# A hybrid decoder layer with recurrence, compressed attention and gated feed-forward

A Trainium2 kernel in Tile, and a series of changes to it. Each change is traced through the code, then its result is given.

The kernel normalises 512 tokens, projects them, runs a chunked recurrence and an attention branch, projects back with a residual, and then runs a gated feed-forward block. The operands of the projections and of the feed-forward are split into a high and a low part, and `mm3` sums three PE products into PSUM. The feed-forward walks 11 quarters of 256 hidden units; per quarter, `Weights` loads blocks of `w_gate` and `w_up`, forms the sums T1 to T4, and seven block products replace eight. SBUF tiles come from one pool whose tags have fixed slot counts, such as four for `L`, three for `t2` and two each for `whi` and `wlo`. Data dependencies and slot releases order the engines, and `tc.issue_after` adds issue-order edges on single engines.

## The inputs

The reference program's inputs, by name, type and shape:

~~~text
x: float32 [1, 512, 1024]
positions: int32 [1, 512]
norm_mix: float32 [1, 1024]
w_in: float32 [1, 1024, 3128]
mu_shift: float32 [1, 1824]
w0: float32 [1, 512]
w2: float32 [1, 64, 512]
a0: float32 [1, 512]
a2: float32 [1, 64, 512]
g2: float32 [1, 160, 512]
k_k: float32 [1, 512]
k_a: float32 [1, 512]
r_k: float32 [1, 8, 64]
lnx_w: float32 [1, 512]
lnx_b: float32 [1, 512]
pe_k: float32 [1, 32, 64]
wk1: float32 [1, 2048, 256]
bk1: float32 [1, 256]
wk2: float32 [1, 256, 64]
pe_v: float32 [1, 32, 64]
wv1: float32 [1, 2048, 256]
bv1: float32 [1, 256]
wv2: float32 [1, 256, 64]
w_out: float32 [1, 1024, 1024]
norm_ffn: float32 [1, 1024]
w_gate: float32 [1, 1024, 2816]
w_up: float32 [1, 1024, 2816]
w_down: float32 [1, 2816, 1024]
norm_final: float32 [1024]
~~~

## The kernel

This version passes the check below. Parts that the changes do not touch are left out, as marked.

~~~python
import math
from contextlib import ExitStack
import concourse.bass as bass
import concourse.tile as tile
from concourse import mybir
from concourse._compat import with_exitstack
F32 = mybir.dt.float32
F32R = mybir.dt.float32r
BF16 = mybir.dt.bfloat16
I32 = mybir.dt.int32
AF = mybir.ActivationFunctionType
OP = mybir.AluOpType
AX = mybir.AxisListType
PSUM = bass.MemoryType.PSUM
S, D = 512, 1024
NT, KB = S // 128, D // 128
RW, NW = 512, 512
RCOLS, INC = 1824, 3128
DFF = 2816
HD = 64
NCH = S // 64
EPS, LNX_EPS = 1e-6, 64e-5
MASK = -1e30
DECAY = math.exp(-0.5)
INV_FREQ = [1.0, 0.1939227432012558, 0.03760603070259094, 0.007292664609849453, 0.0014142135623842478,
            0.00027424818836152554, 5.3182957344688475e-05, 1.0313385246263351e-05]
TWO_PI = 6.283185
def turn_parts(n, bits=12):
    from fractions import Fraction
    pi = Fraction(314159265358979323846264338327950288419716939937510582097494459, 10 ** 62)
    rest, parts, unit = 1 / (2 * pi), [], Fraction(1, 2 ** 14)
    for _ in range(n):
        q = int(rest / unit)
        parts.append(float(q * unit))
        rest -= q * unit
        unit /= 2 ** bits
    return parts
@with_exitstack
def hybrid_layer(ctx: ExitStack, tc: tile.TileContext, x, positions, norm_mix, w_in, mu_shift, w0, w2, a0, a2,
                 g2, k_k, k_a, r_k, lnx_w, lnx_b, pe_k, wk1, bk1, wk2, pe_v, wv1, bv1, wv2, w_out, norm_ffn,
                 w_gate, w_up, w_down, norm_final, out):
    nc = tc.nc
    PE, DVE, ACT, POOL = nc.tensor, nc.vector, nc.scalar, nc.gpsimd
    sb = ctx.enter_context(tc.tile_pool(name="sb", bufs=1))
    pp = ctx.enter_context(tc.tile_pool(name="pp", bufs=1, space=PSUM))
    PS_BUFS = {"ra": 2, "rb": 1, "pj": 2, "s": 2, "o": 1}
    WARM = 10
    def ps(tag, shape=(128, 512), dtype=F32):
        return pp.tile(list(shape), dtype, name="ps_" + tag, tag=tag, bufs=PS_BUFS[tag])
    PAD = 64
    SB_BUFS = {"L": 4, "b8": 6, "t4": 4, "t2": 3, "wraw": 3, "whi": 2, "wlo": 2}
    def st(shape, tag, bufs=1, dtype=F32):
        return sb.tile(list(shape), dtype, name=tag, tag=tag, bufs=SB_BUFS.get(tag, bufs))
    xf = x.rearrange("b s d -> (b s) d")
    of = out.rearrange("b s d -> (b s) d")
    w_in, w_out, w_gate, w_up, w_down = (w.rearrange("l a b -> (l a) b") for w in (w_in, w_out, w_gate, w_up, w_down))
    def bcast_row(v):
        return bass.AP(tensor=v.tensor, offset=v.offset, ap=[[0, 128], [1, D]])
    def load(src, n):
        b = src.shape[0] // 128
        raw = st([128, 2048], "wraw")[:, 0:b * n].rearrange("p (k n) -> p k n", n=n)
        nc.sync.dma_start(raw, src.rearrange("(k p) n -> p k n", p=128))
        return raw
    kvw = RCOLS + NW
    ident = st([128, 128], "ident")
    POOL.memset(ident, 1.0)
    POOL.affine_select(ident, ident, pattern=[[1, 128]], compare_op=OP.is_equal, fill=0.0, base=0, channel_multiplier=-1)
    eps_t = st([128, 3], "eps")
    POOL.memset(eps_t[:, 0:1], EPS)
    POOL.memset(eps_t[:, 1:2], LNX_EPS)
    ACT.activation(eps_t[:, 2:3], eps_t[:, 0:1], AF.Sqrt)
    xt = st([128, NT, D], "L")
    gain = st([128, D], "t4")
    raw0 = st([128, 2048], "wraw").rearrange("p (k n) -> p k n", n=256)
    w0v = w_in[:, kvw:kvw + 256].rearrange("(k p) n -> p k n", p=128)
    for o in (0, 512):
        nc.sync.dma_start(xt[:, 0, o:o + 512], xf[0:128, o:o + 512])
    nc.sync.dma_start(gain, bcast_row(norm_mix))
    nc.sync.dma_start(raw0[:, 0:4], w0v[:, 0:4])
    nc.sync.dma_start(xt[:, 1], xf[128:256])
    nc.sync.dma_start(raw0[:, 4:8], w0v[:, 4:8])
    for t in range(2, NT):
        nc.sync.dma_start(xt[:, t], xf[t * 128:(t + 1) * 128])
    raw1 = load(w_in[:, 1536:1792], 256)
    scr = st([128, 520], "t2")
    rows, per, posf4 = scr[0:64, 0:128], scr[0:32, 128:256], scr[0:4, 256:384]
    posi = scr[0:4, 384:512].bitcast(I32)
    POOL.memset(rows, 0.0)
    row0 = {}
    at = 0
    for name, v, n in (("mu", mu_shift, 14), ("w0", w0, 4), ("a0", a0, 4), ("k_k", k_k, 4), ("k_a", k_a, 4),
                       ("r_k", r_k, 4), ("lnx_w", lnx_w, 4), ("lnx_b", lnx_b, 4), ("bk1", bk1, 2), ("bv1", bv1, 2)):
        row0[name] = at
        nc.sync.dma_start(rows[at:at + n, :], bass.AP(tensor=v.tensor, offset=v.offset, ap=[[128, n], [1, 128]]))
        at += n
        if name == "mu":
            nc.sync.dma_start(rows[at:at + 1, 0:32], bass.AP(tensor=v.tensor, offset=v.offset + 1792, ap=[[32, 1], [1, 32]]))
            at += 1
    nc.sync.dma_start(posi, positions.rearrange("b (t p) -> (b t) p", p=128))
    cm = st([128, 1024], "t4")
    wc2 = cm[:, 0:256].rearrange("p (a u d) -> p a u d", a=2, u=2)
    posci = st([64, 1], "posci", dtype=I32)
    POOL.memset(posci, 0)
    for g in range(2):
        nc.sync.dma_start(posci[g * 32:g * 32 + 31], bass.AP(tensor=positions.tensor, offset=positions.offset + 31,
                                                               ap=[[16, 31], [1, 1]]))
    for a, w in enumerate((pe_k, pe_v)):
        nc.sync.dma_start(per[a * 16:(a + 1) * 16], w.rearrange("l (j q) d -> (l j) (q d)", q=2))
    lora = st([128, RW], "lora")
    nc.sync.dma_start(lora[0:64], w2.rearrange("l a b -> (l a) b"))
    nc.sync.dma_start(lora[64:128], a2.rearrange("l a b -> (l a) b"))
# ... lines 112 to 117 left out
    for a, w in enumerate((wk2, wv2)):
        nc.sync.dma_start(wc2[:, a], w.rearrange("l (u p) d -> p (l u) d", p=128))
    def split(src, hi, lo, pool=False, lo_pool=False):
        if pool:
            POOL.tensor_copy(hi, src)
        else:
            ACT.activation(hi, src, AF.Copy)
        pool = pool or lo_pool
        (POOL if pool else DVE).tensor_sub(lo, src, hi.bitcast(F32))
    def parts(raw, tags=("whi", "wlo"), pool=False, lo_pool=False, off=0):
        b, n = raw.shape[1:]
        hi, lo = (st([128, 2048 + PAD], tag, 2, F32R) for tag in tags)
        v = [t[:, off:off + b * n].rearrange("p (k n) -> p k n", n=n) for t in (hi, lo)]
        with tc.high_priority():
            for k in range(0, b, max(b // 2, 1)):
                e = k + max(b // 2, 1)
                split(raw[:, k:e], v[0][:, k:e], v[1][:, k:e], pool, lo_pool)
        return v
    def weights(src, n):
        return parts(load(src, n))
    def mm3(o, lh, ll, rh, rl, start, stop):
        PE.matmul(o, lh, rh, start=start, stop=False)
        PE.matmul(o, lh, rl, start=False, stop=False)
        PE.matmul(o, ll, rh, start=False, stop=stop)
    last = {}
    def rstd_of(src, cut=()):
        junk = st([128, D], "t2", dtype=BF16)
        ss = st([128, 4], "ss", 4)
        bias = eps_t[:, 0:1]
        if len(cut) == 2:
            ACT.activation(junk[:, cut[0]], src[:, cut[0]], AF.Square, accum_out=ss[:, 3:4])
            DVE.tensor_scalar(ss[:, 3:4], ss[:, 3:4], 1.0 / D, EPS, op0=OP.mult, op1=OP.add)
            bias, junk, src = ss[:, 3:4], junk[:, cut[1]], src[:, cut[1]]
        ACT.activation(junk, src, AF.Square, accum_out=ss[:, 0:1])
        last["sq"] = ACT.activation(ss[:, 1:2], ss[:, 0:1], AF.Sqrt, scale=1.0 / D, bias=bias).ins
        DVE.reciprocal(ss[:, 2:3], ss[:, 1:2])
        return ss[:, 2:3]
    def norm_transposed(src, gain, hT, lT, halves=False):
        xn2 = st([128, 2, D], "b8")
        for t in range(NT):
            s = src(t)
            cut = (slice(0, 512), slice(512, D)) if halves and t == 0 else (slice(0, D),)
            r = rstd_of(s, cut)
            xn = xn2[:, t % 2]
            for c in cut:
                DVE.scalar_tensor_tensor(xn[:, c], s[:, c], r, gain[:, c], op0=OP.mult, op1=OP.mult)
            for k0 in range(0, KB, 4):
                p = ps("s")
                for k in range(4):
                    PE.transpose(p[:, k * 128:(k + 1) * 128], xn[:, (k0 + k) * 128:(k0 + k + 1) * 128], ident)
                pv = p.rearrange("p (k n) -> p k n", n=128)
                sl = slice(t * 128, (t + 1) * 128)
                split(pv, hT[:, k0:k0 + 4, sl], lT[:, k0:k0 + 4, sl])
            yield
    turn = [0]
    def pj():
        turn[0] += 1
        return ps(("pj", "ra")[turn[0] % 2])
    def proj_tile(w, c0, m=128):
        p = pj()
        for k in range(KB):
            mm3(p[0:m], w[0][:, k, c0:c0 + m], w[1][:, k, c0:c0 + m], xh[:, k], xl[:, k], k == 0, k == KB - 1)
        return p
    def proj_tok(w, t, m=1):
        n = w[0].shape[2]
        p = pj()
        for u in range(m):
            sl = slice((t + u) * 128, (t + u + 1) * 128)
            for k in range(KB):
                mm3(p[:, u * n:u * n + n], xh[:, k, sl], xl[:, k, sl], w[0][:, k], w[1][:, k], k == 0, k == KB - 1)
        return p[:, 0:m * n]
    def mix(p, j, o, m=128):
        tm = st([128, S + 1], "t2")
        DVE.memset(tm[0:m, 0:1], 0.0)
        ACT.activation(tm[0:m, 1:S + 1], p[0:m], AF.Copy, scale=cs[0:m, j:j + 1])
        DVE.scalar_tensor_tensor(o, p[0:m], omu[0:m, j:j + 1], tm[0:m, 0:S], op0=OP.mult, op1=OP.add)
    def rotate(o, src, tab, scale=1.0):
        m, tt, n = src.shape[0:3]
        ACT.activation(o, src, AF.Copy, scale=scale)
        ta, tb = (st([128, 8, 16], "rot", 2)[0:m, 0:tt * n].rearrange("p (t n) d -> p t n d", t=tt) for _ in range(2))
        cosv, sinv = (v[:, :, None, :].to_broadcast([m, tt, n, 16]) for v in tab)
        DVE.tensor_mul(ta, o[:, :, :, 0:16], cosv)
        for a in (0, 8):
            DVE.tensor_mul(tb[:, :, :, a:a + 8], o[:, :, :, 8 - a:16 - a], sinv[:, :, :, a:a + 8])
        DVE.tensor_add(o[:, :, :, 0:16], ta, tb)
    def ch(v):
        return v.rearrange("p (c t) -> p c t", t=64)
    identr = st([128, 128], "identr", dtype=F32R)
    ACT.activation(identr, ident, AF.Copy)
    idle = ps("o")
# ... lines 208 to 214 left out
    POOL.memset(ones2[64:128, 64:128], 1.0)
    negb = st([128, S], "negb", dtype=BF16)
    POOL.memset(negb, 0.0)
    POOL.affine_select(negb, negb, pattern=[[-1, S]], compare_op=OP.is_ge, fill=MASK, base=S - 128, channel_multiplier=1)
# ... lines 219 to 226 left out
    for q in range(4):
        h = amaskd[32 * q:32 * q + 32]
        POOL.affine_select(h, h, pattern=[[1, 64]], compare_op=OP.is_gt, fill=0.0, base=0, channel_multiplier=-1)
        if q % 2:
            POOL.memset(h[:, 32:64], 0.0)
    smask = st([128, S], "smask")
    POOL.memset(smask, 1.0)
    POOL.memset(smask.rearrange("p (c t) -> p c t", t=64)[:, :, 0], 0.0)
    cvalid = st([128, NT, 32], "cvalid", dtype=BF16)
    POOL.memset(cvalid, 1.0)
    POOL.affine_select(cvalid, cvalid, pattern=[[128, NT], [-16, 32]], compare_op=OP.is_ge, fill=0.0, base=-31, channel_multiplier=1)
    POOL.memset(cvalid[:, :, 31], 0.0)
    cneg = st([128, NT, 32], "cneg", dtype=BF16)
    DVE.tensor_scalar(cneg, cvalid, -MASK, MASK, op0=OP.mult, op1=OP.add)
    hidT = cm[:, 256:512].rearrange("p (a u n) -> p a u n", a=2, u=2)
# ... lines 242 to 245 left out
    for p in range(2):
        POOL.affine_select(epair[:, p], epair[:, p], pattern=[[-2, 64]], compare_op=OP.is_equal, fill=0.0, base=-p, channel_multiplier=1)
    xh = st([128, KB, S], "L", dtype=F32R)
    xl = st([128, KB, S], "L", dtype=F32R)
    norm = norm_transposed(lambda t: xt[:, t], gain, xh, xl, True)
    ctok = st([128, NT, 4, 64], "t4")
    for t in range(NT):
        next(norm)
        if t == 0:
            w0p = parts(raw0, off=8)
        ACT.activation(ctok[:, t].rearrange("p h d -> p (h d)"), proj_tok(w0p, t), AF.Copy)
    w1p = parts(raw1, lo_pool=True)
    pt = ps("s")
    PE.transpose(pt[:, 0:64], rows, ident[0:64, 0:64])
    cs = st([128, 64], "cs")
    DVE.tensor_copy(cs, pt[:, 0:64])
    PE.transpose(pt[:, 64:96], per, ident[0:32, 0:32])
    DVE.tensor_copy(cm[:, 640:672], pt[:, 64:96])
    def col(name, i):
        return cs[:, row0[name] + i:row0[name] + i + 1]
# ... lines 266 to 271 left out
    POOL.tensor_copy(posf4, posi)
    rsc = st([128, 13, 40], "t2")
    rsc = [rsc[:, i].rearrange("p (t f) -> p t f", f=8) for i in range(13)]
    ang = rsc[0]
# ... lines 276 to 279 left out
    DVE.tensor_copy(pos[:, 0:4], pt[:, 96:100])
    POOL.tensor_copy(pos[0:64, 4:5], posci)
    invf = rsc[10][:, 0]
    for j, f in enumerate(INV_FREQ):
# ... lines 284 to 291 left out
    def mod(v, magic):
        DVE.tensor_scalar(z_, v, magic, None, op0=OP.add)
        DVE.tensor_scalar(t_, z_, -magic, None, op0=OP.add)
        DVE.tensor_sub(v, v, t_)
    ONE = 1.5 * 2.0 ** 23
# ... lines 297 to 307 left out
    rope = st([128, 2, 5, 16], "rope")
    ACT.activation(sp, acc, AF.Sin, scale=TWO_PI)
    ACT.activation(cp, cosf, AF.Sin, scale=TWO_PI)
    for o in (0, 8):
        POOL.tensor_copy(rope[:, 0, :, o:o + 8], cp)
    POOL.tensor_scalar(rope[:, 1, :, 0:8], sp, -1.0, None, op0=OP.mult)
    POOL.tensor_copy(rope[:, 1, :, 8:16], sp)
    xk = st([128, 2, 2, 256], "t4")
    for a in range(2):
        p = ps("s", (128, 2, 256))
# ... lines 318 to 322 left out
    T = {"xk": xk}
# ... lines 324 to 389 left out
    def rsqrt(o, x):
        y, b = (st([128, 16], "rs", 3)[:, 0:x.shape[1]] for _ in range(2))
        DVE.tensor_scalar(b.bitcast(I32), x.bitcast(I32), 1, None, op0=OP.logical_shift_right)
        DVE.tensor_scalar(y.bitcast(I32), b.bitcast(I32), -1.0, 1597463007.0, op0=OP.mult, op1=OP.add)
        for n in range(3):
            DVE.tensor_mul(b, x, y)
            DVE.scalar_tensor_tensor(b, b, -0.5, y, op0=OP.mult, op1=OP.mult)
            DVE.scalar_tensor_tensor(o if n == 2 else y, b, 1.5, y, op0=OP.add, op1=OP.mult)
    def job_k(half):
        def f(w):
            if "rar" not in T:
                T["rar"] = st([128, 4, 2, S], "L")
            if half == 0:
                T["tb"] = st([128, 4, 2, S], "L")
                T["rk"] = st([128, 4, S], "b8")
                T["rb"] = st([128, 4, S], "b8")
            ep, em, ah, rk = T["ep"], T["em"], T["ah"], T["rk"]
            kx, sq, kn, tk = (T["tb"][:, n] for n in range(4))
            pair = slice(half * 2, half * 2 + 2)
            pr = ps("s", (128, 2, NT, 2))
            for j in range(2):
                i = half * 2 + j
                mix(proj_tile(w, j * 128), 4 + i, kx[:, j])
                ACT.activation(sq[:, j], kx[:, j], AF.Square, scale=col("k_k", i))
                for t in range(NT):
                    PE.matmul(pr[:, j, t], sq[:, j, t * 128:t * 128 + 128], ones2[:, 0:128:64], start=True, stop=True)
            rn = st([128, 16], "rn", 2)
            DVE.tensor_scalar(rn, pr.rearrange("p j t q -> p (j t q)"), 1e-24, None, op0=OP.max)
            rsqrt(rn, rn)
            rx = sq.rearrange("p j (t q d) -> p (j t q) d", t=NT, q=2)
            ACT.activation(rx, rn[:, :, None].to_broadcast([128, 4 * NT, 64]), AF.Copy)
            for j in range(2):
                i = half * 2 + j
                p = ps("rb")
                for t in range(NT):
                    PE.transpose(p[:, t * 128:t * 128 + 128], sq[:, j, t * 128:t * 128 + 128], ident)
                DVE.scalar_tensor_tensor(kn[:, j], kx[:, j], col("k_k", i), p, op0=OP.mult, op1=OP.mult)
                POOL.tensor_scalar(tk[:, j], ah[:, i], col("k_a", i), oka[:, i:i + 1], op0=OP.mult, op1=OP.add)
                DVE.tensor_mul(ch(T["rar"][:, i, 0]), ch(kn[:, j]), ep[:, i, :, 0:64])
            bt = sq
            DVE.scalar_tensor_tensor(bt, kn, -1.0, ah[:, pair], op0=OP.mult, op1=OP.mult)
            DVE.tensor_mul(T["rb"][:, pair], bt, em[:, pair])
            POOL.tensor_mul(tk, tk, kx)
            POOL.tensor_mul(rk[:, pair], tk, em[:, pair])
        return f
    def job_r(half):
        def f(w):
            if "rar" not in T:
                T["rar"] = st([128, 4, 2, S], "L")
            for j in range(2):
                i = half * 2 + j
                rx = st([128, S], "t2")
                mix(proj_tile(w, j * 128), i, rx)
                DVE.tensor_mul(ch(T["rar"][:, i, 1]), ch(rx), T["ep"][:, i, :, 1:65])
        return f
    INNER = ("s", "rb", "s", "o")
    ROWS = 6
# ... lines 447 to 466 left out
    def solve():
        abc = T["abc"] = st([128, NT, 8, 2, 64], "L")
        inner(0)
        blk = st([128, 32, 32], "t4")
        DVE.transpose(blk.rearrange("m s t -> m t s"), abc.rearrange("p t h a s -> p a s (t h)")[:, 0, 0:32])
        T["blk"] = blk
# ... lines 473 to 508 left out
    def solve3():
        rb = T["rb"]
        inner(1)
    def job_v(half):
        def f(w):
            if half == 0:
                T["rv"] = st([128, 4, S], "b8")
            for j in range(2):
                i = half * 2 + j
                mix(proj_tile(w, j * 128), 8 + i, T["rv"][:, i])
        return f
    def tok_pair(w, t):
        return proj_tok(w, t, 2).rearrange("p (t h d) -> p t h d", t=2, h=4)
    def tab_pair(t):
        return rope[:, 0, t:t + 2], rope[:, 1, t:t + 2]
    def job_vt(w):
        vp = st([128, 2, 1024], "b8")
        T["vtok"] = vp[:, 0].rearrange("p (t b g d) -> p t b g d", t=NT, b=2, g=2)
        T["pg"] = vp[:, 1].rearrange("p (c a i d) -> p c a i d", c=2, a=2, i=4)
        for t in (0, 2):
            rotate(T["vtok"][:, t:t + 2].rearrange("p t b g d -> p t (b g) d"), tok_pair(w, t), tab_pair(t))
# ... lines 530 to 559 left out
    def job_qs(half):
        def f(w):
            if half == 0:
                T["qtok"] = st([128, NT, 8, 64], "b8")
            for t in (0, 2):
                rotate(T["qtok"][:, t:t + 2, 4 * half:4 * half + 4], tok_pair(w, t), tab_pair(t), 0.125)
        return f
    def job_cmp1(a, half):
        def f(w):
            if half == 0:
                T["ph"] = ps("o")
            win = st([128, 8, 2, 2, 32], "t4", dtype=F32R)
            wf = st([128, 8, 2, 31], "t2")
            POOL.memset(win.bitcast(F32)[:, :, :, :, 31], 0.0)
            x0 = T["xk"][:, a, :, half * 8:half * 8 + 1]
            xv = bass.AP(tensor=x0.tensor, offset=x0.offset, ap=[list(x0.ap[0]), [1, 8], [256, 2], [8, 31]])
            DVE.tensor_add(wf, xv, pet[:, a, half * 8:half * 8 + 8, None, None].to_broadcast([128, 8, 2, 31]))
            ACT.activation(win[:, :, 0, :, 0:31], wf, AF.Copy)
            DVE.tensor_sub(win[:, :, 1, :, 0:31], wf, win[:, :, 0, :, 0:31].bitcast(F32))
            for j in range(8):
                for x in range(2):
                    PE.matmul(T["ph"][:, 0:256], win[:, j].rearrange("p x g n -> p (x g n)"), w[x][:, j],
                              start=half + j + x == 0, stop=half * 8 + j + x == 16)
            if half == 1:
                ACT.activation(hs, T["ph"][:, 0:256], AF.Copy)
        return f
    def hidden(a, b1):
        for u in range(2):
            p = ps("s")
            PE.matmul(p[:, 0:64], hs[:, u * 128:u * 128 + 128], ident2, start=True, stop=True)
            sg = st([128, 64], "rot", 2)
            ACT.activation(sg, p[:, 0:64], AF.Exp, scale=-1.0, bias=nb1[:, a * 2 + u:a * 2 + u + 1])
            DVE.tensor_scalar(sg, sg, 1.0, None, op0=OP.add)
            DVE.reciprocal(sg, sg)
            DVE.scalar_tensor_tensor(hidT[:, a, u], p[:, 0:64], col(b1, u), sg, op0=OP.add, op1=OP.mult)
    def compressed():
# ... lines 596 to 603 left out
        for g in range(2):
# ... lines 605 to 609 left out
            for h in range(4):
                DVE.tensor_copy(vcb[h * 32:h * 32 + 32, g, h], p[h * 32:h * 32 + 32, 0:64])
        kcA = st([128, 2, 2, 32], "kcA", dtype=F32R)
        kc2 = st([64, 4, 64], "rp", dtype=F32R)
        for a in range(2):
            ACT.activation(kc2[:, a], kct[:, 0], AF.Copy)
# ... lines 616 to 628 left out
    def cols(c0, n=256):
        return lambda: load(w_in[:, c0:c0 + n], n)
    def load_tail():
        raw = st([128, 2048], "wraw")[:, 0:448].rearrange("p (k n) -> p k n", n=56)
        nc.sync.dma_start(raw[:, :, 0:32], w_in[:, 1792:1824].rearrange("(k p) n -> p k n", p=128))
        nc.sync.dma_start(raw[:, :, 32:56], w_in[:, 3104:3128].rearrange("(k p) n -> p k n", p=128))
        return raw
    def cmp_jobs(w1, a):
        m = w1.rearrange("l a b -> (l a) b")
        return [(lambda h=h: load(m[h * 1024:h * 1024 + 1024], 256), job_cmp1(a, h)) for h in range(2)]
    def load_kv(c):
        raw = st([128, 2048], "wraw").rearrange("p (k n) -> p k n", n=256)
        for b in range(2):
            c0 = kvw + 256 + c + 256 * b
            nc.sync.dma_start(raw[:, :, b * 128:b * 128 + 128], w_in[:, c0:c0 + 128].rearrange("(k p) n -> p k n", p=128))
        return raw
    mk, mv = cmp_jobs(wk1, 0), cmp_jobs(wv1, 1)
    def then(job, *fs):
        return job[0], lambda w: [f(w) if f is job[1] else f() for f in (job[1],) + fs]
    hk, hv = lambda: hidden(0, "bk1"), lambda: hidden(1, "bv1")
    jobs = [(None, job_lat), (load_tail, job_tail), (cols(1024), job_v(0)), mk[0], then((cols(1280), job_v(1)), gate), mk[1], then((cols(512), job_k(0)), hk), mv[0], (cols(768), job_k(1)), then(mv[1], hv), then((cols(0), job_r(0)), solve, compressed), (cols(256), job_r(1)), then((lambda: load_kv(128), job_vt), solve2), (lambda: load_kv(0), job_ks), then((cols(RCOLS), job_qs(0)), solve3, solve4), (cols(RCOLS + 256), job_qs(1))]
    moving = [jobs[i][1] for i in (3, 5, 7, 9, 12, 13, 14, 15)]
    raws, w = [jobs[1][0]()], w1p
    for n, (_, f) in enumerate(jobs):
        if n + 2 < len(jobs):
            raws.append(jobs[n + 2][0]())
        wn = parts(raws.pop(0), off=8 if jobs[n + 1][1] in moving else 0) if raws else None
        f(w)
        w = wn
    rar, abc, rb, rk_, rv, dend, gate_ = (T[n] for n in ("rar", "abc", "rb", "rk", "rv", "dend", "gate"))
    aro = st([128, 3, 8, 64], "whi")
    yuv = st([128, 2048], "wlo")
    ybd = yuv[:, 0:1024].rearrange("p (h n) -> p h n", h=8)
    uv = yuv[:, 1024:2048].rearrange("p (c h n) -> p c h n", c=2, h=8)
    az = st([128, 8, 128], "t4")
    qt2 = st([128, 1024], "t4")
    sk, rh = (qt2[:, 512 * i:512 * i + 512].rearrange("p (i s) -> p i s", i=4) for i in range(2))
    wbk = st([128, 1536], "wraw")
    W = wbk[:, 0:512].rearrange("p (h n) -> p h n", h=8)
    bk = wbk[:, 512:1536].rearrange("p (c h n) -> p c h n", c=2, h=8)
    mst = st([128, 2, 4, 64], "smask")
    pg = T["pg"]
    POOL.memset(ybd, 0.0)
    PQ = [(i, par, 2 * i + par, slice(par * 64, par * 64 + 64)) for i in range(4) for par in range(2)]
    def stage_a(t):
        tl = slice(t * 128, t * 128 + 128)
        HALF = [(c, slice(c * 64, c * 64 + 64), slice(64 - c * 64, 128 - c * 64)) for c in range(2)]
# ... lines 676 to 693 left out
        for n, src in enumerate((rar[:, :, 0, tl], rv[:, :, tl], rb[:, :, tl], sk)):
# ... lines 695 to 700 left out
            elif n == 1:
                vs = st([128, 8], "vs", 2)
                DVE.tensor_reduce(vs, pv, axis=AX.X, op=OP.add)
                for c, cr, co in HALF:
                    DVE.scalar_tensor_tensor(uv[co, c], vs[cr, :, None].to_broadcast([64, 8, 64]), -1.0 / 64, pv[cr], op0=OP.mult, op1=OP.add)
            else:
                for c, cr, co in HALF:
                    ACT.activation(bk[cr if n == 2 else co, c], pv[cr], AF.Copy)
        p = ps("ra", (128, 8, 64))
        for h in range(8):
# ... lines 711 to 746 left out
    def stage_b(t, M):
        ys = rar[:, :, 0, t * 128:t * 128 + 128]
        for c in range(2):
# ... lines 750 to 752 left out
            if M is None:
                M = mst[:, 0]
# ... lines 755 to 764 left out
            M = Mn
        return M
    def cb(name):
        return cs[:, row0[name]:row0[name] + 4, None].to_broadcast([128, 4, 128])
    def bonus_of(t):
        return abc[:, t, 4:8].rearrange("p h a s -> p h (a s)")
    def bonus(t):
        tl = slice(t * 128, t * 128 + 128)
        tmp = bonus_of(t)
        for i in range(4):
            DVE.scalar_tensor_tensor(tmp[:, i], rar[:, i, 1, tl], col("r_k", i), rk_[:, i, tl], op0=OP.mult, op1=OP.mult)
        p = ps("rb", (128, 4, 128))
        PE.matmul(p, ones2, tmp, start=True, stop=True)
        DVE.tensor_mul(tmp, p, rv[:, :, tl])
        POOL.tensor_add(tmp, tmp, cb("lnx_b"))
# ... lines 780 to 801 left out
    M = None
    for t in range(NT):
# ... lines 804 to 806 left out
        M = stage_b(t, M)
# ... lines 808 to 826 left out
    for t in range(NT):
# ... lines 828 to 855 left out
        for bs, g in ((bs, g) for bs in (((0, 1),) if both else ((0,), (1,))) for g in range(2)):
# ... lines 857 to 860 left out
            for x in range(4):
                h = g * 4 + x
                pS = ps("s")[:, 0:nb * n].rearrange("p (b n) -> p b n", b=nb)
                PE.matmul(pS, qT[:, h, ql], kA[:, b0:b0 + nb, g, 0:n], start=True, stop=False)
                PE.matmul(pS, qT[:, h, ql], kB[:, b0:b0 + nb, g, 0:n], start=False, stop=True)
                m = st([128, 2, 3], "m", 5)
                pr = prr[:, x, 0:nb * n].rearrange("p (b n) -> p b n", b=nb)
                for i in range(nb):
                    DVE.tensor_tensor_reduce(pr[:, i], pS[:, i], negb[:, S - n:S], scale=-1.0, scalar=3e38, op0=OP.add, op1=OP.min, accum_out=m[:, i, 0:1])
                    ACT.activation(pr[:, i], pr[:, i], AF.Exp, scale=-1.0, bias=m[:, i, 0:1], accum_out=m[:, i, 1:2])
                DVE.reciprocal(m[:, 0:nb, 2], m[:, 0:nb, 1])
                for i in range(nb):
# ... lines 873 to 876 left out
                if x == 3:
                    DVE.tensor_copy(pTs[:, x % 2, 0:blocks, x // 2], pT[:, 0:blocks])
                else:
                    ACT.activation(pTs[:, x % 2, 0:blocks, x // 2], pT[:, 0:blocks], AF.Copy)
            for j in range(blocks):
                for par in range(2):
                    q = slice(par * 64, par * 64 + 64)
                    PE.matmul(po[q, 2 * g:2 * g + 2], vtok[:, j % (t + 1), b0 + j // (t + 1), g], pTs[:, par, j], start=False, stop=g == 1 and bs[-1] == 1 and j == blocks - 1)
        ACT.activation(yn[:, :, ql], po, AF.Copy)
    x2 = st([128, NT, D], "L")
    nc.sync.dma_start(x2, xf.rearrange("(t p) d -> p t d", p=128))
    ORDER = ["s", "s", "pj", "pj", "ra", "ra", "o", "rb"]
    def accumulate(hi, lo, w, blocks, ahead=None, rows=None, banks=None, empty=None):
        rows = rows or [n * 256 for n in range(blocks // 2)]
        banks = banks or [ps(o) for o in ORDER]
        empty = empty or banks
        ws = {}
        def run(ks, t):
            for f in range(2):
                for k in ks:
                    a, b = hi(k, t), lo(k, t)
                    wh, wl = (v[:, k % 2, f * 512:f * 512 + 512] for v in ws[k // 2])
                    o = banks[t * 2 + f]
                    mm3(o, a, b, wh, wl, k == 0 and any(o is e for e in empty), k == blocks - 1)
# ... lines 901 to 910 left out
    def jit(src):
        ring = st([128, 4, 2, S], "L", dtype=F32R)
        done = {}
        def part(j):
            def f(k, t):
                if k not in done:
                    done[k] = ring[:, k % 4]
                    split(src(k), done[k][:, 0], done[k][:, 1])
                return done[k][:, j, t * 128:t * 128 + 128]
            return f
        return part(0), part(1)
    gain2 = st([128, D], "t4")
    nc.sync.dma_start(gain2, bcast_row(norm_ffn))
    NF = DFF // 128
    HK = KB // 2
    def operand(tag, off=0):
        v = st([128, 2048 + (PAD if tag in ("whi", "wlo") else 0)], tag, dtype=F32R)[:, off:off + 2048]
        v = v.rearrange("p (x k n) -> p x k n", x=2, n=256)
        return v[:, 0], v[:, 1]
    raw = st([128, KB, S], "L")
    Aa = st([128, 2, 2, HK, 256], "L", dtype=F32R)
    A = {"A11": (Aa[:, 0, 0], Aa[:, 0, 1]), "A12": (Aa[:, 1, 0], Aa[:, 1, 1])}
    def ffn_norm(src):
        xn2 = st([128, 2, D], "b8")
        for t in range(NT):
            s = src(t)
            xn = xn2[:, t % 2]
            with tc.high_priority(offset=1000000 if t in () else None):
                r = rstd_of(s)
                last["xn"] = DVE.scalar_tensor_tensor(xn, s, r, gain2, op0=OP.mult, op1=OP.mult).ins
            tl = slice(t * 128, t * 128 + 128)
            c = slice(t % 2 * 128, t % 2 * 128 + 128)
            def put(name, v):
                hi, lo = (o[:, :, c] for o in A[name])
                last[t] = last[name] = ACT.activation(hi, v, AF.Copy).ins, DVE.tensor_sub(lo, v, hi.bitcast(F32)).ins
            for kh in range(2):
                p = ps("s")
                for i in range(HK):
                    last["pe"] = PE.transpose(p[:, i * 128:(i + 1) * 128], xn[:, (kh * HK + i) * 128:(kh * HK + i + 1) * 128], ident).ins
                rv = raw[:, kh * HK:kh * HK + HK, tl]
                ACT.activation(rv, p.rearrange("p (k n) -> p k n", n=128), AF.Copy)
                if t < 2:
                    put(("A11", "A12")[kh], rv)
            if t >= 2:
                if t == 2:
                    A["S2"], A["S1"], A["S4"] = operand("gin"), operand("kB"), operand("b8")
                    Ab = st([128, 2, 2, HK, 256], "L", dtype=F32R)
                    A["S3"], A["A22"] = (Ab[:, 0, 0], Ab[:, 0, 1]), (Ab[:, 1, 0], Ab[:, 1, 1])
                t0 = slice((t - 2) * 128, (t - 2) * 128 + 128)
                a11, a21, a12, a22 = (raw[:, kh * HK:kh * HK + HK, x] for kh in range(2) for x in (t0, tl))
                s1 = st([128, HK, 128], "t2")
                DVE.tensor_sub(s1, a22, a21)
                DVE.tensor_sub(a21, a11, a21)
                DVE.scalar_tensor_tensor(a11, s1, -1.0, a11, op0=OP.mult, op1=OP.subtract)
                put("S2", a11)
                put("S1", s1)
                put("S3", a21)
                DVE.scalar_tensor_tensor(a12, a12, -1.0, a11, op0=OP.mult, op1=OP.subtract)
                put("S4", a12)
                put("A22", a22)
            yield
    turn2 = [0]
    class Weights:
        def __init__(self, q):
            def quarter(w, kh):
                return w[kh * 512:kh * 512 + 512, q * 256:q * 256 + 256].rearrange("(k p) n -> p k n", p=128)
            r = st([128, 2, HK, 256], "wraw")
            self.b11, self.b21 = r[:, 0], r[:, 1]
            nc.sync.dma_start(self.b11, quarter(w_gate, 0))
            nc.sync.dma_start(self.b21, quarter(w_gate, 1))
            self.q, self.quarter = q, quarter
        def put(self, name, v, tag=None):
            if tag is None:
                tag = ("whi", "wlo")[turn2[0] % 2]
                turn2[0] += 1
            o = operand(tag, 56 if tag != "b8" else 0)
            split(v, *o)
            setattr(self, name, o)
        def begin(self, tag=None):
            with tc.high_priority():
                self.put("B11", self.b11, tag)
                self.put("B21", self.b21, tag)
        def load_rest(self):
            self.b22 = st([128, 2048], "wraw")[:, 0:1024].rearrange("p (k n) -> p k n", n=256)
            if self.q % 2:
                tt = st([128, 4, HK, 256], "L")
                self.t1, self.t2, self.t3 = (tt[:, i] for i in range(3))
            else:
                self.t1, self.t2, self.t3 = (st([128, HK, 256], "t4") for _ in range(3))
            nc.sync.dma_start(self.t1, self.quarter(w_gate, 0))
            nc.sync.dma_start(self.b22, self.quarter(w_up, 1))
            nc.sync.dma_start(self.t3, self.quarter(w_up, 0))
            with tc.high_priority():
                POOL.dma_start(self.t1, self.quarter(w_up, 0), accum_op=OP.add)
                POOL.dma_start(self.t3, self.quarter(w_up, 1), accum_op=OP.add)
        def middle(self, tag=None):
            with tc.high_priority():
                DVE.tensor_add(self.t2, self.t1, self.b22)
                self.put("T2", self.t2, tag)
                self.put("T1", self.t1, tag)
        def end(self):
            with tc.high_priority():
                self.put("T3", self.t3)
                self.put("B22", self.b22)
                DVE.tensor_add(self.t2, self.t2, self.b21)
                self.put("T4", self.t2)
    ws = {}
    def ahead():
        ws[0] = Weights(0)
        ws[0].begin("b8")
        ws[0].load_rest()
        ws[0].middle("b8")
    norm = ffn_norm(lambda t: x2[:, t])
    for t, banks in accumulate(*jit(lambda k: rar[:, k, 0] if k < 4 else yn[:, k % 4]), w_out, 8, ahead):
        with tc.high_priority():
            for f in range(2):
                sl = slice(f * 512, f * 512 + 512)
# ... lines 1028 to 1030 left out
    def prod(w, a):
        o = ps(("pj", "ra", "s")[turn3[0] % 3], (128, 2, 256))
        turn3[0] += 1
        for j in range(2):
            for i in range(HK):
                js = slice(j * 128, j * 128 + 128)
                mm3(o[:, j], w[0][:, i, js], w[1][:, i, js], a[0][:, i], a[1][:, i], i == 0 and j == 0, i == HK - 1 and j == 1)
        return o
    hid, hid4, part = [], [], {}
    def first_products(q):
        if q % 2 == 0:
            part["h"] = st([128, 4, S], "b8") if q < NF // 2 - 1 else st([128, 2, S], "t4")
            hid4.append(part["h"])
        hq = part["h"][:, q % 2 * 2:q % 2 * 2 + 2]
        hid.extend(hq[:, j] for j in range(2))
        w = ws[q]
        u, g0 = st([128, 2, 256], "t4" if q == 1 else "t2"), st([128, 2, 256], "smask" if q == 1 else "t2")
        p = prod(w.B11, A["A11"])
        with tc.high_priority():
            ACT.activation(u, p, AF.Copy)
        p = prod(w.B21, A["A12"])
        with tc.high_priority():
            DVE.tensor_add(g0, p, u)
        ACT.activation(g0, g0, AF.Silu)
        part[q] = u, g0, hq
    def last_products(q):
        w = ws.pop(q)
        u, g0, hq = part.pop(q)
        v, u1 = st([128, 2, 256], "t2"), st([128, 2, 256], "t2" if q == 1 else ("lora", "smask")[q % 2])
        p = prod(w.T2, A["S2"])
        with tc.high_priority():
            DVE.tensor_add(u, p, u)
        p = prod(w.T1, A["S1"])
        with tc.high_priority():
            DVE.tensor_add(v, p, u)
        p = prod(w.T3, A["S3"])
        with tc.high_priority():
            DVE.tensor_add(u, p, u)
            DVE.tensor_add(u1, p, v)
        p = prod(w.B22, A["S4"])
        with tc.high_priority():
            DVE.tensor_add(v, p, v)
        DVE.scalar_tensor_tensor(hq[:, :, 0:256], v, -1.0, g0, op0=OP.mult, op1=OP.mult)
        p = prod(w.T4, A["A22"])
        with tc.high_priority():
            DVE.tensor_add(u, p, u)
        ACT.activation(u, u, AF.Silu)
        DVE.scalar_tensor_tensor(hq[:, :, 256:512], u1, -1.0, u, op0=OP.mult, op1=OP.mult)
    ws[1] = Weights(1)
    with tc.issue_after(last["sq"]), tc.issue_after(last["xn"]):
        ws[1].begin()
    with tc.issue_after(last["S4"][0]), tc.issue_after(last["S4"][1]):
        ws[0].end()
    first_products(0)
    with tc.issue_after(last["pe"]):
        first_products(1)
    last_products(0)
    for q in range(1, NF // 2):
        if q > 1:
# ... lines 1090 to 1097 left out
    GROUPS = ((0, 12), (4, 16))
    PLAIN = (8, 9, 10, 11, 20, 21)
    halves = [(hid4[a // 4], hid4[b // 4]) for a, b in GROUPS]
    lo_, hi_ = slice(0, 512), slice(512, 1024)
    def down(row, f):
        return w_down[row * 128:row * 128 + 512, f * 512:f * 512 + 512].rearrange("(k p) n -> p k n", p=128)
    def a_side(v):
        o = operand(("whi", "wlo")[turn2[0] % 2])
        turn2[0] += 1
        split(v, *o)
        return o
    def b_side(v):
        o = st([128, 2, 4, 512], "L", dtype=F32R)
        with tc.high_priority():
            for h in (slice(0, 2), slice(2, 4)):
                split(v[h.start // 2] if type(v) is list else v[:, h], o[:, 0, h], o[:, 1, h])
        return o[:, 0], o[:, 1]
    def block4(row, f, tag):
        v = st([128, 4, 512], tag)
        nc.sync.dma_start(v, down(row, f))
        return v
    def multiply(banks, a, b, first, last=False):
        for i in range(4):
            for t in range(2):
                tl = slice(t * 128, t * 128 + 128)
                mm3(banks[t], a[0][:, i, tl], a[1][:, i, tl], b[0][:, i], b[1][:, i], first and i == 0, last and i == 3)
    left, right = slice(0, 256), slice(256, 512)
    m1, m5, m6, m7 = ([ps(o) for o in two] for two in (("o", "rb"), ("pj", "pj"), ("ra", "ra"), ("s", "s")))
    t2s = []
    for n, (a, b) in enumerate(GROUPS):
        one, two = halves[n]
        a11, a21, a12, a22 = (h[:, :, x] for h in (one, two) for x in (left, right))
        lead, end = n == 0, n == 1
        t1, t2 = block4(a, 0, "wraw"), block4(b, 1, ("gin", "kB")[n])
        t3 = st([128, 4, 512], "wraw") if lead else None
        t3 = [t3[:, 2 * i:2 * i + 2] if lead else st([128, 2, 512], "t4") for i in range(2)]
        for i in range(2):
            nc.sync.dma_start(t3[i], down(a, 1)[:, 2 * i:2 * i + 2])
        t2s.append(t2)
        DVE.tensor_sub(a21, a22, a21)
        multiply(m1, a_side(a11), b_side(t1), lead, end)
        DVE.tensor_add(a11, a21, a11)
        with tc.high_priority():
            for i in range(2):
                h = slice(2 * i, 2 * i + 2)
                DVE.tensor_add(t1[:, h], t1[:, h], t3[i])
                POOL.dma_start(t3[i], down(b, 1)[:, h], accum_op=OP.add)
            DVE.tensor_add(t2, t2, t1)
# ... lines 1146 to 1204 left out
_INS = ['x', 'positions', 'norm_mix', 'w_in', 'mu_shift', 'w0', 'w2', 'a0', 'a2', 'g2', 'k_k', 'k_a', 'r_k', 'lnx_w',
        'lnx_b', 'pe_k', 'wk1', 'bk1', 'wk2', 'pe_v', 'wv1', 'bv1', 'wv2', 'w_out', 'norm_ffn', 'w_gate', 'w_up',
        'w_down', 'norm_final']
def kernel(**inputs):
# ... lines 1209 to 1215 left out
    for name in _INS:
        a = _np.ascontiguousarray(inputs[name])
        arrays[f"in_{name}_dram"] = a
        args.append(nc.dram_tensor(f"in_{name}_dram", a.shape, _mybir.dt.from_np(a.dtype), kind="ExternalInput").ap())
    args.append(nc.dram_tensor("out_0_dram", (1, S, D), F32, kind="ExternalOutput").ap())
# ... lines 1221 to 1225 left out
~~~

## The check

Each version is built for the chip and then run in the instruction-level simulator with its race detector on. The run must end, and the outputs must be finite and agree with the reference within bounds. A version can fail by a data race (a PSUM bank conflict among them), a semaphore race, a deadlock, NaN or inf, wrong values, a read of memory that it has not written, or a refusal by the build. The simulator fills memory that was never written with NaN and refuses most reads of bytes that still belong to an earlier tile. Tile gives a tile its slot at its first write; tiles of one tag take their slots in the order in which the code first writes them, while other ready work may be reordered; a deadlock over slots is found when the kernel is built.

## Change 1, to the kernel above

~~~diff
--- before.py
+++ after.py
@@ -930,14 +930,14 @@
     raw = st([128, KB, S], "L")
     Aa = st([128, 2, 2, HK, 256], "L", dtype=F32R)
     A = {"A11": (Aa[:, 0, 0], Aa[:, 0, 1]), "A12": (Aa[:, 1, 0], Aa[:, 1, 1])}
+    last = {}
     def ffn_norm(src):
         xn2 = st([128, 2, D], "b8")
         for t in range(NT):
             s = src(t)
+            r = rstd_of(s)
             xn = xn2[:, t % 2]
-            with tc.high_priority(offset=1000000 if t in () else None):
-                r = rstd_of(s)
-                last["xn"] = DVE.scalar_tensor_tensor(xn, s, r, gain2, op0=OP.mult, op1=OP.mult).ins
+            DVE.scalar_tensor_tensor(xn, s, r, gain2, op0=OP.mult, op1=OP.mult)
             tl = slice(t * 128, t * 128 + 128)
             c = slice(t % 2 * 128, t % 2 * 128 + 128)
             def put(name, v):
@@ -1077,7 +1077,7 @@
         ACT.activation(u, u, AF.Silu)
         DVE.scalar_tensor_tensor(hq[:, :, 256:512], u1, -1.0, u, op0=OP.mult, op1=OP.mult)
     ws[1] = Weights(1)
-    with tc.issue_after(last["sq"]), tc.issue_after(last["xn"]):
+    with tc.issue_after(last[2][0]), tc.issue_after(last[2][1]):
         ws[1].begin()
     with tc.issue_after(last["S4"][0]), tc.issue_after(last["S4"][1]):
         ws[0].end()
~~~

The change rebinds `last` to an empty dict before `ffn_norm`, drops the `last["xn"]` record there, and queues `ws[1].begin()` behind `last[2][0]` and `last[2][1]` instead of `last["sq"]` and `last["xn"]`. Two things are to be checked: whether `last[2]` holds the intended ACT and DVE instructions when `ws[1].begin()` is traced, and whether the `whi` and `wlo` slots that `begin` writes come free under the new ordering.

`put` stores `last[t] = last[name] = ACT.activation(hi, v, AF.Copy).ins, DVE.tensor_sub(lo, v, hi.bitcast(F32)).ins`, a pair with ACT first. `rstd_of` and `put` look `last` up when they run, so the entries of this norm go to the new dict. At `t == 2` the puts run as S2, S1, S3, S4, A22, so `last[2]` ends as A22's pair. The retained line that reads `last["S4"]` needs those same puts, so the key exists.

`ws[0].begin("b8")` and `ws[0].middle("b8")` leave `turn2` at 0, so B11 takes one of two `whi` slots and B21 one of two `wlo` slots. A22's pair reads `raw` and writes `Ab`, an `L` tile, so it needs nothing from `begin`. Readers of older `whi` and `wlo` tiles are traced earlier and gain no edge.

`ws[0].end()` then adds T3 to `whi`, B22 to `wlo`, and T4 as a third `whi` tile. `first_products(1)` reads B11 without needing T4, with `u` in `t4` and `g0` in `smask`, and so frees that slot. Quarter 0's `u`, `g0` and `v` fit the three `t2` slots. The dropped `high_priority` block set a priority among ready work and carried no data or slot wait. No wait closes a circle.

Verdict: it passes the check.

Result: the version passed the check.

## Change 2, to the kernel above

~~~diff
--- before.py
+++ after.py
@@ -997,6 +997,10 @@
                 self.t1, self.t2, self.t3 = (tt[:, i] for i in range(3))
             else:
                 self.t1, self.t2, self.t3 = (st([128, HK, 256], "t4") for _ in range(3))
+            if self.q == 1:
+                nc.sync.dma_start(self.t3, self.quarter(w_up, 0))
+                nc.sync.dma_start(self.b22, self.quarter(w_up, 1))
+                return
             nc.sync.dma_start(self.t1, self.quarter(w_gate, 0))
             nc.sync.dma_start(self.b22, self.quarter(w_up, 1))
             nc.sync.dma_start(self.t3, self.quarter(w_up, 0))
~~~

The change makes `load_rest` for `q` equal to 1 load only `self.t3` and `self.b22` and return before the load of `self.t1` and the two accumulating DMAs. Two things are to be checked: whether `self.t1` has been written when `middle` reads it, and whether `self.t3` holds the sum that the `T3` product needs when `end` splits it.

For odd `q`, `tt = st([128, 4, HK, 256], "L")` is one 16384-byte row per partition: `self.t1` is bytes 0 to 4095, `self.t2` 4096 to 8191, `self.t3` 8192 to 12287. With `q` equal to 1 the early `return` leaves one DMA into this tile, the load of `self.t3`. That write claims an `L` slot, and many `L` tiles, from `xt` onward, have used the four slots before. `middle` then issues `DVE.tensor_add(self.t2, self.t1, self.b22)`. Bytes 0 to 4095 were not written for this tile and still belong to the slot's earlier owner, so the simulator refuses the read. A chip would add those stale bytes into T2.

`self.t3` holds only `quarter(w_up, 0)`, because the skipped accumulating DMA was what added `quarter(w_up, 1)`. `self.put("T3", self.t3)` in `end` would therefore split B12 where B12+B22 is needed. That second fault reads written memory and would show only in the compared output. The outputs are compared after the run, and the refused read stops the run first.

Verdict: it reads memory that it has not written, or goes out of bounds.

Result: the version read memory that it had not written, or went out of bounds.

~~~text
RuntimeError: Attempt to read data for sbuf tensor L_5061 (id: 332) accessed memory that's potentially conflicting with
  - L_4395 (line 53, id: 279)
~~~

## Change 3, on top of change 1

~~~diff
--- before.py
+++ after.py
@@ -139,7 +139,6 @@
         PE.matmul(o, lh, rh, start=start, stop=False)
         PE.matmul(o, lh, rl, start=False, stop=False)
         PE.matmul(o, ll, rh, start=False, stop=stop)
-    last = {}
     def rstd_of(src, cut=()):
         junk = st([128, D], "t2", dtype=BF16)
         ss = st([128, 4], "ss", 4)
@@ -149,7 +148,7 @@
             DVE.tensor_scalar(ss[:, 3:4], ss[:, 3:4], 1.0 / D, EPS, op0=OP.mult, op1=OP.add)
             bias, junk, src = ss[:, 3:4], junk[:, cut[1]], src[:, cut[1]]
         ACT.activation(junk, src, AF.Square, accum_out=ss[:, 0:1])
-        last["sq"] = ACT.activation(ss[:, 1:2], ss[:, 0:1], AF.Sqrt, scale=1.0 / D, bias=bias).ins
+        ACT.activation(ss[:, 1:2], ss[:, 0:1], AF.Sqrt, scale=1.0 / D, bias=bias)
         DVE.reciprocal(ss[:, 2:3], ss[:, 1:2])
         return ss[:, 2:3]
     def norm_transposed(src, gain, hT, lT, halves=False):
@@ -1044,7 +1043,7 @@
         hq = part["h"][:, q % 2 * 2:q % 2 * 2 + 2]
         hid.extend(hq[:, j] for j in range(2))
         w = ws[q]
-        u, g0 = st([128, 2, 256], "t4" if q == 1 else "t2"), st([128, 2, 256], "smask" if q == 1 else "t2")
+        u, g0 = st([128, 2, 256], "t2"), st([128, 2, 256], "smask" if q == 1 else "t2")
         p = prod(w.B11, A["A11"])
         with tc.high_priority():
             ACT.activation(u, p, AF.Copy)
~~~

The change removes the first `last` dict and the `last["sq"]` record in `rstd_of`, and gives `u` in `first_products(1)` the tag `t2` instead of `t4`. Two things are to be checked: whether every remaining use of `last` comes after the binding before `ffn_norm`, and whether the three `t2` slots cover all `t2` tiles live from `first_products(0)` through `last_products(0)`.

`rstd_of` no longer touches `last`. The remaining records are made inside `ffn_norm`, and `last[2]`, `last["S4"]` and `last["pe"]` are read after it has run. All of these follow the binding that stands before `ffn_norm`, so the first place holds.

`first_products(0)` puts `u` and `g0` in `t2`, two of three slots. `first_products(1)` now puts its `u` there as well, the third, with `g0` in `smask`. `last_products(0)` adds T2's product into its `u`, then reaches `DVE.tensor_add(v, p, u)`, the first write of `v`, a fourth `t2` tile.

Quarter 0's `g0` is released after it multiplies `v`, and its `u` after it multiplies `u1`, which is formed from `v`. Both wait for `v`. Quarter 1's `u` is kept in `part[1]` until `last_products(1)`, whose final multiply needs `u1`. For `q == 1` that `u1`, and its `v`, are `t2` tiles that must be first written after quarter 0's `v`. Three slots are held, each released only after a fourth is granted, so the build finds a deadlock.

Verdict: it deadlocks.

Result: the version deadlocked.

~~~text
DeadlockException: Deadlock detected!
Tile kB_7404 (needed by I-7405, InstDMACopy from kernel.py::1116) is waiting for a slot of tag 'kB' (without tag= or offset=, a tile's tag is its name) of pool 'sb' (bufs=1); all of that tag's slots are held by kB_4717.
Tile gin_7261 (needed by I-7262, InstDMACopy from kernel.py::1116) is waiting for a slot of tag 'gin' (without tag= or offset=, a tile's tag is its name) of pool 'sb' (bufs=1); all of that tag's slots are held by gin_4716.
Tile t2_4924 (needed by I-4977, InstTensorTensor from kernel.py::1064) is waiting for a slot of tag 't2' (without tag= or offset=, a tile's tag is its name) of pool 'sb' (bufs=3); all of that tag's slots are held by t2_4814, t2_4815, t2_4869.
[cut]
~~~

## Change 4, on top of change 1

This one passes the check and is taken as given; a later change starts from it.

~~~diff
--- before.py
+++ after.py
@@ -47,8 +47,7 @@
     WARM = 10
     def ps(tag, shape=(128, 512), dtype=F32):
         return pp.tile(list(shape), dtype, name="ps_" + tag, tag=tag, bufs=PS_BUFS[tag])
-    PAD = 64
-    SB_BUFS = {"L": 4, "b8": 6, "t4": 4, "t2": 3, "wraw": 3, "whi": 2, "wlo": 2}
+    SB_BUFS = {"L": 4, "b8": 6, "t4": 4, "t2": 4, "wraw": 3, "whi": 2, "wlo": 2}
     def st(shape, tag, bufs=1, dtype=F32):
         return sb.tile(list(shape), dtype, name=tag, tag=tag, bufs=SB_BUFS.get(tag, bufs))
     xf = x.rearrange("b s d -> (b s) d")
@@ -65,6 +64,7 @@
     ident = st([128, 128], "ident")
     POOL.memset(ident, 1.0)
     POOL.affine_select(ident, ident, pattern=[[1, 128]], compare_op=OP.is_equal, fill=0.0, base=0, channel_multiplier=-1)
+    posci = st([64, 1], "posci", dtype=I32)
     eps_t = st([128, 3], "eps")
     POOL.memset(eps_t[:, 0:1], EPS)
     POOL.memset(eps_t[:, 1:2], LNX_EPS)
@@ -99,7 +99,6 @@
     nc.sync.dma_start(posi, positions.rearrange("b (t p) -> (b t) p", p=128))
     cm = st([128, 1024], "t4")
     wc2 = cm[:, 0:256].rearrange("p (a u d) -> p a u d", a=2, u=2)
-    posci = st([64, 1], "posci", dtype=I32)
     POOL.memset(posci, 0)
     for g in range(2):
         nc.sync.dma_start(posci[g * 32:g * 32 + 31], bass.AP(tensor=positions.tensor, offset=positions.offset + 31,
@@ -124,10 +123,10 @@
             ACT.activation(hi, src, AF.Copy)
         pool = pool or lo_pool
         (POOL if pool else DVE).tensor_sub(lo, src, hi.bitcast(F32))
-    def parts(raw, tags=("whi", "wlo"), pool=False, lo_pool=False, off=0):
+    def parts(raw, tags=("whi", "wlo"), pool=False, lo_pool=False):
         b, n = raw.shape[1:]
-        hi, lo = (st([128, 2048 + PAD], tag, 2, F32R) for tag in tags)
-        v = [t[:, off:off + b * n].rearrange("p (k n) -> p k n", n=n) for t in (hi, lo)]
+        hi, lo = (st([128, 2048], tag, 2, F32R) for tag in tags)
+        v = [t[:, 0:b * n].rearrange("p (k n) -> p k n", n=n) for t in (hi, lo)]
         with tc.high_priority():
             for k in range(0, b, max(b // 2, 1)):
                 e = k + max(b // 2, 1)
@@ -139,7 +138,6 @@
         PE.matmul(o, lh, rh, start=start, stop=False)
         PE.matmul(o, lh, rl, start=False, stop=False)
         PE.matmul(o, ll, rh, start=False, stop=stop)
-    last = {}
     def rstd_of(src, cut=()):
         junk = st([128, D], "t2", dtype=BF16)
         ss = st([128, 4], "ss", 4)
@@ -149,7 +147,7 @@
             DVE.tensor_scalar(ss[:, 3:4], ss[:, 3:4], 1.0 / D, EPS, op0=OP.mult, op1=OP.add)
             bias, junk, src = ss[:, 3:4], junk[:, cut[1]], src[:, cut[1]]
         ACT.activation(junk, src, AF.Square, accum_out=ss[:, 0:1])
-        last["sq"] = ACT.activation(ss[:, 1:2], ss[:, 0:1], AF.Sqrt, scale=1.0 / D, bias=bias).ins
+        ACT.activation(ss[:, 1:2], ss[:, 0:1], AF.Sqrt, scale=1.0 / D, bias=bias)
         DVE.reciprocal(ss[:, 2:3], ss[:, 1:2])
         return ss[:, 2:3]
     def norm_transposed(src, gain, hT, lT, halves=False):
@@ -252,7 +250,7 @@
     for t in range(NT):
         next(norm)
         if t == 0:
-            w0p = parts(raw0, off=8)
+            w0p = parts(raw0)
         ACT.activation(ctok[:, t].rearrange("p h d -> p (h d)"), proj_tok(w0p, t), AF.Copy)
     w1p = parts(raw1, lo_pool=True)
     pt = ps("s")
@@ -647,12 +645,11 @@
         return job[0], lambda w: [f(w) if f is job[1] else f() for f in (job[1],) + fs]
     hk, hv = lambda: hidden(0, "bk1"), lambda: hidden(1, "bv1")
     jobs = [(None, job_lat), (load_tail, job_tail), (cols(1024), job_v(0)), mk[0], then((cols(1280), job_v(1)), gate), mk[1], then((cols(512), job_k(0)), hk), mv[0], (cols(768), job_k(1)), then(mv[1], hv), then((cols(0), job_r(0)), solve, compressed), (cols(256), job_r(1)), then((lambda: load_kv(128), job_vt), solve2), (lambda: load_kv(0), job_ks), then((cols(RCOLS), job_qs(0)), solve3, solve4), (cols(RCOLS + 256), job_qs(1))]
-    moving = [jobs[i][1] for i in (3, 5, 7, 9, 12, 13, 14, 15)]
     raws, w = [jobs[1][0]()], w1p
     for n, (_, f) in enumerate(jobs):
         if n + 2 < len(jobs):
             raws.append(jobs[n + 2][0]())
-        wn = parts(raws.pop(0), off=8 if jobs[n + 1][1] in moving else 0) if raws else None
+        wn = parts(raws.pop(0)) if raws else None
         f(w)
         w = wn
     rar, abc, rb, rk_, rv, dend, gate_ = (T[n] for n in ("rar", "abc", "rb", "rk", "rv", "dend", "gate"))
@@ -923,9 +920,8 @@
     nc.sync.dma_start(gain2, bcast_row(norm_ffn))
     NF = DFF // 128
     HK = KB // 2
-    def operand(tag, off=0):
-        v = st([128, 2048 + (PAD if tag in ("whi", "wlo") else 0)], tag, dtype=F32R)[:, off:off + 2048]
-        v = v.rearrange("p (x k n) -> p x k n", x=2, n=256)
+    def operand(tag):
+        v = st([128, 2, HK, 256], tag, dtype=F32R)
         return v[:, 0], v[:, 1]
     raw = st([128, KB, S], "L")
     Aa = st([128, 2, 2, HK, 256], "L", dtype=F32R)
@@ -983,7 +979,7 @@
             if tag is None:
                 tag = ("whi", "wlo")[turn2[0] % 2]
                 turn2[0] += 1
-            o = operand(tag, 56 if tag != "b8" else 0)
+            o = operand(tag)
             split(v, *o)
             setattr(self, name, o)
         def begin(self, tag=None):
@@ -1044,7 +1040,7 @@
         hq = part["h"][:, q % 2 * 2:q % 2 * 2 + 2]
         hid.extend(hq[:, j] for j in range(2))
         w = ws[q]
-        u, g0 = st([128, 2, 256], "t4" if q == 1 else "t2"), st([128, 2, 256], "smask" if q == 1 else "t2")
+        u, g0 = st([128, 2, 256], "t2"), st([128, 2, 256], "smask" if q == 1 else "t2")
         p = prod(w.B11, A["A11"])
         with tc.high_priority():
             ACT.activation(u, p, AF.Copy)
~~~

## Change 5, on top of change 4

~~~diff
--- before.py
+++ after.py
@@ -47,7 +47,7 @@
     WARM = 10
     def ps(tag, shape=(128, 512), dtype=F32):
         return pp.tile(list(shape), dtype, name="ps_" + tag, tag=tag, bufs=PS_BUFS[tag])
-    SB_BUFS = {"L": 4, "b8": 6, "t4": 4, "t2": 4, "wraw": 3, "whi": 2, "wlo": 2}
+    SB_BUFS = {"L": 4, "b8": 6, "t4": 4, "t2": 3, "wraw": 3, "whi": 2, "wlo": 2}
     def st(shape, tag, bufs=1, dtype=F32):
         return sb.tile(list(shape), dtype, name=tag, tag=tag, bufs=SB_BUFS.get(tag, bufs))
     xf = x.rearrange("b s d -> (b s) d")
@@ -64,7 +64,6 @@
     ident = st([128, 128], "ident")
     POOL.memset(ident, 1.0)
     POOL.affine_select(ident, ident, pattern=[[1, 128]], compare_op=OP.is_equal, fill=0.0, base=0, channel_multiplier=-1)
-    posci = st([64, 1], "posci", dtype=I32)
     eps_t = st([128, 3], "eps")
     POOL.memset(eps_t[:, 0:1], EPS)
     POOL.memset(eps_t[:, 1:2], LNX_EPS)
@@ -99,6 +98,7 @@
     nc.sync.dma_start(posi, positions.rearrange("b (t p) -> (b t) p", p=128))
     cm = st([128, 1024], "t4")
     wc2 = cm[:, 0:256].rearrange("p (a u d) -> p a u d", a=2, u=2)
+    posci = st([64, 1], "posci", dtype=I32)
     POOL.memset(posci, 0)
     for g in range(2):
         nc.sync.dma_start(posci[g * 32:g * 32 + 31], bass.AP(tensor=positions.tensor, offset=positions.offset + 31,
~~~

The change sets the buffer count of `t2` from four to three and moves the allocation of `posci` down to just before its memset. Two things are to be checked: whether `posci` is allocated and fully written before `POOL.tensor_copy` reads it into `pos`, and whether three `t2` slots let `v` in `last_products(0)` get its slot while `u` and `g0` of the open quarters are live.

`posci = st([64, 1], "posci", dtype=I32)` now stands directly above `POOL.memset(posci, 0)`, which writes all 64 rows. The two DMAs then overwrite rows 0 to 30 and 32 to 62. `POOL.tensor_copy(pos[0:64, 4:5], posci)` is traced later and reads only written rows, so the move is harmless.

In the version it starts from, `first_products` gives `u` the tag `t2` in every quarter. Quarter 0 takes two `t2` slots for `u` and `g0`. Quarter 1 takes one for `u`, its `g0` being in `smask`. With the count at three the tag is now full. `last_products(0)` next needs a slot for `v` at `DVE.tensor_add(v, p, u)`.

Quarter 0's `g0` is last read together with `v`, and its `u` together with `u1`, which is computed from `v`, so neither can leave first. Quarter 1's `u` is last read in `last_products(1)` beside `u1`, which for `q == 1` is itself a `t2` tile and comes after quarter 0's `v` in first-write order. Every holder waits for `v`, and `v` waits for a holder: a deadlock.

Verdict: it deadlocks.

Result: the version deadlocked.

~~~text
DeadlockException: Deadlock detected!
Tile kB_7404 (needed by I-7405, InstDMACopy from kernel.py::1113) is waiting for a slot of tag 'kB' (without tag= or offset=, a tile's tag is its name) of pool 'sb' (bufs=1); all of that tag's slots are held by kB_4717.
Tile gin_7261 (needed by I-7262, InstDMACopy from kernel.py::1113) is waiting for a slot of tag 'gin' (without tag= or offset=, a tile's tag is its name) of pool 'sb' (bufs=1); all of that tag's slots are held by gin_4716.
Tile t2_4924 (needed by I-4977, InstTensorTensor from kernel.py::1061) is waiting for a slot of tag 't2' (without tag= or offset=, a tile's tag is its name) of pool 'sb' (bufs=3); all of that tag's slots are held by t2_4814, t2_4815, t2_4869.
[cut]
~~~

## Change 6, to the kernel above

~~~diff
--- before.py
+++ after.py
@@ -252,7 +252,7 @@
     for t in range(NT):
         next(norm)
         if t == 0:
-            w0p = parts(raw0, off=8)
+            w0p = parts(raw0, off=48)
         ACT.activation(ctok[:, t].rearrange("p h d -> p (h d)"), proj_tok(w0p, t), AF.Copy)
     w1p = parts(raw1, lo_pool=True)
     pt = ps("s")
@@ -652,7 +652,7 @@
     for n, (_, f) in enumerate(jobs):
         if n + 2 < len(jobs):
             raws.append(jobs[n + 2][0]())
-        wn = parts(raws.pop(0), off=8 if jobs[n + 1][1] in moving else 0) if raws else None
+        wn = parts(raws.pop(0), off=48 if jobs[n + 1][1] in moving else 0) if raws else None
         f(w)
         w = wn
     rar, abc, rb, rk_, rv, dend, gate_ = (T[n] for n in ("rar", "abc", "rb", "rk", "rv", "dend", "gate"))
@@ -969,6 +969,7 @@
                 put("S4", a12)
                 put("A22", a22)
             yield
+    SHIFT = {"B11": 16, "B21": 16, "T2": 48, "T1": 56, "T3": 16, "B22": 48, "T4": 16}
     turn2 = [0]
     class Weights:
         def __init__(self, q):
@@ -983,7 +984,7 @@
             if tag is None:
                 tag = ("whi", "wlo")[turn2[0] % 2]
                 turn2[0] += 1
-            o = operand(tag, 56 if tag != "b8" else 0)
+            o = operand(tag, SHIFT[name] if tag != "b8" else 0)
             split(v, *o)
             setattr(self, name, o)
         def begin(self, tag=None):
@@ -997,6 +998,10 @@
                 self.t1, self.t2, self.t3 = (tt[:, i] for i in range(3))
             else:
                 self.t1, self.t2, self.t3 = (st([128, HK, 256], "t4") for _ in range(3))
+            if self.q == 1:
+                nc.sync.dma_start(self.t3, self.quarter(w_up, 0))
+                nc.sync.dma_start(self.b22, self.quarter(w_up, 1))
+                return
             nc.sync.dma_start(self.t1, self.quarter(w_gate, 0))
             nc.sync.dma_start(self.b22, self.quarter(w_up, 1))
             nc.sync.dma_start(self.t3, self.quarter(w_up, 0))
@@ -1005,6 +1010,8 @@
                 POOL.dma_start(self.t3, self.quarter(w_up, 1), accum_op=OP.add)
         def middle(self, tag=None):
             with tc.high_priority():
+                if self.q == 1:
+                    DVE.tensor_add(self.t1, self.b11, self.t3)
                 DVE.tensor_add(self.t2, self.t1, self.b22)
                 self.put("T2", self.t2, tag)
                 self.put("T1", self.t1, tag)
~~~

The change moves the split weights that stood at offset 8 to offset 48, gives each `Weights` operand its own offset from `SHIFT`, and for `q` equal to 1 loads only `self.t3` and `self.b22`, forming `self.t1` in `middle`. Two things are to be checked: whether every shifted view stays inside its `whi` or `wlo` tile, and whether `self.t3` holds the sum that the `T3` product needs when `end` splits it.

The `whi` and `wlo` tiles are 2048 + 64 = 2112 columns wide. `parts` at `off=48` ends at column 2096 or earlier, since `b * n` is at most 2048. The largest entry of `SHIFT` is 56, ending at 2104, and all seven names that `put` receives are keys. The `b8` operands keep offset 0, so every view stays inside its tile.

For `q` equal to 1, `load_rest` loads B12 into `self.t3` and B22 into `self.b22`, then returns before the accumulating DMAs. `middle` forms `self.t1` as B11+B12 and `self.t2` as B11+B12+B22, both correct and from written memory. `end` then executes `self.put("T3", self.t3)`, and `self.t3` is still B12 alone, where T3 must be B12+B22.

The product `prod(w.T3, A["S3"])` therefore lacks B22·(a11−a21). It enters both `u` and `u1`, the gate and up values of tokens 256 to 511 in hidden units 256 to 511. Tokens 0 to 255 use `v`, which skips T3. The second half of the output is wrong.

Verdict: it gives wrong values.

Result: the version gave wrong values.

~~~text
output 0 (1, 512, 1024): relative error 3.966e-01 (under 2e-2 is asked for); farthest at (0, 422, 722): 27.57611846923828 for -32.116268157958984
~~~
